# Reordering the step list that interleaves the projection pairs, HGRN2 heads, gate projections and attention heads

A Trainium2 kernel in Tile, reviewed for correctness before it was run.

## The reference

~~~python
import math
import jax, jax.numpy as jnp
from jax import lax
import numpy as np
D_MODEL = 1024
BATCH = 1
SEQ = 1024
DEPTH = 1
CHUNK = 64
Q_BLOCK = 128
A_HEADS = 8
A_HEAD_DIM = 64
A_WIDTH = A_HEADS * A_HEAD_DIM
B_EXPAND = 128
B_WIDTH = D_MODEL // 2
B_HEADS = B_WIDTH // B_EXPAND
B_DK = B_EXPAND
B_DV = B_WIDTH // B_HEADS
FFN_HIDDEN = int(math.ceil((8 * D_MODEL / 3) / 256) * 256)
ALPHA = (2 * DEPTH) ** 0.25
BETA = (8 * DEPTH) ** -0.25
LN_EPS = 1e-5
RMS_EPS = 1e-6
IN_WIDTHS = [A_WIDTH, A_WIDTH, A_WIDTH, A_HEADS,
             B_WIDTH, B_WIDTH, B_WIDTH, B_WIDTH,
             D_MODEL, D_MODEL]
IN_TOTAL = int(sum(IN_WIDTHS))
IN_SPLITS = [int(s) for s in np.cumsum(IN_WIDTHS)[:-1]]
kernel_name = "fox_hgrn2_gated_hybrid_deepnorm"
def layer_norm(x, g, b):
    xf = x.astype(jnp.float32)
    mu = jnp.mean(xf, axis=-1, keepdims=True)
    var = jnp.mean(jnp.square(xf - mu), axis=-1, keepdims=True)
    y = (xf - mu) * lax.rsqrt(var + LN_EPS) * g.astype(jnp.float32) + b.astype(jnp.float32)
    return y.astype(x.dtype)
def fox_attention(q, k, v, log_f):
    B, S, H, dh = q.shape
    nb = S // Q_BLOCK
    F = jnp.cumsum(log_f, axis=1).transpose(0, 2, 1)
    kh = k.transpose(0, 2, 1, 3)
    vh = v.transpose(0, 2, 1, 3)
    qb = q.reshape(B, nb, Q_BLOCK, H, dh).transpose(1, 0, 3, 2, 4)
    fq = F.reshape(B, H, nb, Q_BLOCK).transpose(2, 0, 1, 3)
    starts = jnp.arange(nb, dtype=jnp.int32) * Q_BLOCK
    key_pos = jnp.arange(S, dtype=jnp.int32)
    scale = dh ** -0.5
    def one_block(args):
        q_i, fq_i, start = args
        s = jnp.einsum('bhqd,bhkd->bhqk', q_i, kh).astype(jnp.float32) * scale
        s = s + fq_i[..., None] - F[:, :, None, :]
        q_pos = start + jnp.arange(Q_BLOCK, dtype=jnp.int32)
        causal = key_pos[None, :] <= q_pos[:, None]
        p = jax.nn.softmax(jnp.where(causal, s, -jnp.inf), axis=-1)
        return jnp.einsum('bhqk,bhkd->bhqd', p.astype(vh.dtype), vh)
    o = lax.map(one_block, (qb, fq, starts))
    return o.transpose(1, 0, 3, 2, 4).reshape(B, S, H * dh)
def hgrn2_chunkwise(q, k, v, log_f):
    B, S, H, dk = q.shape
    dv = v.shape[-1]
    nc = S // CHUNK
    def to_chunks(t):
        return t.reshape(B, nc, CHUNK, H, t.shape[-1]).transpose(1, 0, 3, 2, 4)
    qc, kc, vc, gc = to_chunks(q), to_chunks(k), to_chunks(v), to_chunks(log_f)
    incl = jnp.tril(jnp.ones((CHUNK, CHUNK), dtype=bool))
    def step(state, inp):
        q_i, k_i, v_i, g_i = inp
        b = jnp.cumsum(g_i, axis=2)
        o_inter = jnp.einsum('bhtd,bhde->bhte', q_i * jnp.exp(b), state)
        diff = b[:, :, :, None, :] - b[:, :, None, :, :]
        decay = jnp.exp(jnp.where(incl[None, None, :, :, None], diff, -jnp.inf))
        attn = jnp.einsum('bhtd,bhtsd,bhsd->bhts', q_i, decay, k_i)
        o_intra = jnp.einsum('bhts,bhse->bhte', attn, v_i)
        b_last = b[:, :, -1:, :]
        k_dec = k_i * jnp.exp(b_last - b)
        new_state = (jnp.exp(b_last[:, :, 0, :])[..., None] * state
                     + jnp.einsum('bhsd,bhse->bhde', k_dec, v_i))
        return new_state, o_inter + o_intra
    s0 = jnp.zeros((B, H, dk, dv), jnp.float32)
    _, o = lax.scan(step, s0, (qc, kc, vc, gc))
    return o.transpose(1, 0, 3, 2, 4).reshape(B, S, H, dv)
def hybrid_mixer(x, w_in, b_f, lb, norm_g, w_pa, w_pb, w_o):
    B, S, _ = x.shape
    proj = x @ w_in
    q_a, k_a, v_a, f_a, q_b, f_b, i_b, g_b, gate_a, gate_b = jnp.split(proj, IN_SPLITS, axis=-1)
    log_fa = jax.nn.log_sigmoid(f_a.astype(jnp.float32) + b_f.astype(jnp.float32))
    shp_a = (B, S, A_HEADS, A_HEAD_DIM)
    y_a = fox_attention(q_a.reshape(shp_a), k_a.reshape(shp_a), v_a.reshape(shp_a), log_fa)
    lbh = lb.astype(jnp.float32).reshape(B_HEADS, B_DK)
    f = lbh + (1.0 - lbh) * jax.nn.sigmoid(f_b.astype(jnp.float32).reshape(B, S, B_HEADS, B_DK))
    qh = jax.nn.silu(q_b.astype(jnp.float32)).reshape(B, S, B_HEADS, B_DK)
    vh = i_b.astype(jnp.float32).reshape(B, S, B_HEADS, B_DV)
    o_b = hgrn2_chunkwise(qh, 1.0 - f, vh, jnp.log(f))
    o_b = o_b * lax.rsqrt(jnp.mean(jnp.square(o_b), axis=-1, keepdims=True) + RMS_EPS)
    o_b = o_b * norm_g.astype(jnp.float32)
    y_b = (o_b.reshape(B, S, B_WIDTH) * jax.nn.sigmoid(g_b.astype(jnp.float32))).astype(x.dtype)
    p_a = y_a @ w_pa
    p_b = y_b @ w_pb
    merged = jax.nn.sigmoid(gate_a) * p_a + jax.nn.sigmoid(gate_b) * p_b
    return merged @ w_o
def swiglu_ffn(x, w_ff_in, w_ff_out):
    h = x @ w_ff_in
    u, g = jnp.split(h, 2, axis=-1)
    return (jax.nn.silu(g) * u) @ w_ff_out
def setup_inputs(seed: int = 0) -> dict:
    key = jax.random.key(seed)
    ks = jax.random.split(key, 16)
    f32 = jnp.float32
    x = jax.random.normal(ks[0], (BATCH, SEQ, D_MODEL), f32)
    col_scale = np.ones((IN_TOTAL,), np.float32)
    col_scale[2 * A_WIDTH:3 * A_WIDTH] = BETA
    v_b_start = 3 * A_WIDTH + A_HEADS + 2 * B_WIDTH
    col_scale[v_b_start:v_b_start + B_WIDTH] = BETA
    w_in = jax.random.normal(ks[1], (DEPTH, D_MODEL, IN_TOTAL), f32) * (D_MODEL ** -0.5) * jnp.asarray(col_scale)
    b_fgate = jnp.linspace(1.0, 5.0, A_HEADS, dtype=f32)[None, :] + 0.1 * jax.random.normal(ks[2], (DEPTH, A_HEADS), f32)
    hgrn_lb_logits = 0.1 * jax.random.normal(ks[3], (DEPTH, B_WIDTH), f32)
    hgrn_norm_g = 1.0 + 0.02 * jax.random.normal(ks[4], (DEPTH, B_DV), f32)
    w_branch_a = jax.random.normal(ks[5], (DEPTH, A_WIDTH, D_MODEL), f32) * (A_WIDTH ** -0.5) * BETA
    w_branch_b = jax.random.normal(ks[6], (DEPTH, B_WIDTH, D_MODEL), f32) * (B_WIDTH ** -0.5) * BETA
    w_out = jax.random.normal(ks[7], (DEPTH, D_MODEL, D_MODEL), f32) * (D_MODEL ** -0.5) * BETA
    ln1_g = 1.0 + 0.02 * jax.random.normal(ks[8], (DEPTH, D_MODEL), f32)
    ln1_b = 0.02 * jax.random.normal(ks[9], (DEPTH, D_MODEL), f32)
    w_ff_in = jax.random.normal(ks[10], (DEPTH, D_MODEL, 2 * FFN_HIDDEN), f32) * (D_MODEL ** -0.5)
    w_ff_out = jax.random.normal(ks[11], (DEPTH, FFN_HIDDEN, D_MODEL), f32) * (FFN_HIDDEN ** -0.5) * BETA
    ln2_g = 1.0 + 0.02 * jax.random.normal(ks[12], (DEPTH, D_MODEL), f32)
    ln2_b = 0.02 * jax.random.normal(ks[13], (DEPTH, D_MODEL), f32)
    return {"x": x, "w_in": w_in, "b_fgate": b_fgate, "hgrn_lb_logits": hgrn_lb_logits,
            "hgrn_norm_g": hgrn_norm_g, "w_branch_a": w_branch_a, "w_branch_b": w_branch_b,
            "w_out": w_out, "ln1_g": ln1_g, "ln1_b": ln1_b, "w_ff_in": w_ff_in,
            "w_ff_out": w_ff_out, "ln2_g": ln2_g, "ln2_b": ln2_b}
def reference(x, w_in, b_fgate, hgrn_lb_logits, hgrn_norm_g, w_branch_a, w_branch_b,
              w_out, ln1_g, ln1_b, w_ff_in, w_ff_out, ln2_g, ln2_b):
    sm = jax.nn.softmax(hgrn_lb_logits.astype(jnp.float32), axis=0)
    lower_bounds = jnp.cumsum(sm, axis=0) - sm[0:1]
    for l in range(DEPTH):
        mix = hybrid_mixer(x, w_in[l], b_fgate[l], lower_bounds[l], hgrn_norm_g[l],
                           w_branch_a[l], w_branch_b[l], w_out[l])
        x = layer_norm(ALPHA * x + mix, ln1_g[l], ln1_b[l])
        ffn = swiglu_ffn(x, w_ff_in[l], w_ff_out[l])
        x = layer_norm(ALPHA * x + ffn, ln2_g[l], ln2_b[l])
    return x
_drawn_inputs = setup_inputs
def setup_inputs(seed=0):
    import zlib
    import numpy as np
    out = dict(_drawn_inputs(seed))
    spreads = {}
    factors = {'hgrn_norm_g': 8.0, 'ln1_g': 2.883, 'ln1_b': 2.735, 'ln2_g': 2.888, 'ln2_b': 2.747}
    for name, (base, spread) in spreads.items():
        noise = np.random.default_rng([zlib.crc32(name.encode()), seed]).standard_normal(out[name].shape)
        drawn = base * np.exp(spread * noise) if base else spread * noise
        out[name] = __import__('jax').numpy.asarray(drawn.astype(out[name].dtype))
    for name, factor in factors.items():
        out[name] = (out[name] * factor).astype(out[name].dtype)
    return out
~~~

## The kernel before

This version passed the check below.

Parts that the change does not touch are left out, as marked.

~~~python
from contextlib import ExitStack
import numpy as np
import concourse.bass as bass
from concourse import mybir
from concourse._compat import with_exitstack
F32 = mybir.dt.float32
F32R = mybir.dt.float32r
BF16 = mybir.dt.bfloat16
U16 = mybir.dt.uint16
AF = mybir.ActivationFunctionType
ALU = mybir.AluOpType
PSUM = bass.MemoryType.PSUM
DRAM = bass.MemoryType.DRAM
P = 128
S = 1024
D = 1024
KC = D // P
NT = S // P
HA, DH = 8, 64
HB = 4
NB = 512
FF = 2816
CHUNKS = [[(0, n)] if n <= NB else [(0, n - w), (n - w, w)] for n, w in
          ((128, 0), (256, 0), (384, 0), (512, 0), (640, 256), (768, 256), (896, 384), (1024, 512))]
MERGE = {"g": "s"}
SPREAD = {"s": 2, "pt": 2, "pv": 1, "g": 1, "h": 2}
LOOSE = ("ps_s", "gt", "ps_h")
FIRST = 8
WARM = 7
ROUNDS = 36
ORDER = ("b10 00", "b11 01", "b20 21", "r0", "b12 02", "q0", "r1", "b13 03", "q1", "b22 23", "r2", "q2", "q3", "e0", "e1", "r3",
         "e2", "e3", "e4", "e5", "e6", "e7", "a0", "g0", "a1", "g1", "a2", "g2", "a3", "g3", "a4", "g4", "a5", "g5", "a6", "g6", "a7", "g7")
MARGIN = 1.06
SLACK = 400.0
SWITCH = 300.0
RING = 3
ALPHA = 2.0 ** 0.25
LN_EPS = 1e-5
RMS_EPS = 1e-6
LEVELS = (64, 32, 16, 8, 4, 2, 1)
MASKS = 1 + 4 * 62 + 64
BIG = 1e30
class Queue:
    def __init__(self, plan, engine, name):
        self.plan, self.engine, self.name = plan, engine, name
    def __getattr__(self, method):
        return lambda *args, **kw: self.plan.add(self, method, args, kw)
def o_bytes(ap):
    return ap.partition_size() * ap.free_size() * 4
class Plan:
    LAT = {"PE": 197.0, "ACT": 131.0, "DVE": 128.0, "POOL": 66.0, "SP": 2400.0}
    OWN = {"PE": 0.0, "ACT": 0.0, "DVE": 127.0, "POOL": 60.0, "SP": 2400.0}
    SOFT, LANDS, RATE = 950.0, 1050.0, 190.0
    SETS = {AF.Exp: 0, AF.Ln: 0, AF.Sigmoid: 1, AF.Silu: 2}
    def __init__(self, tc):
        self.tc = tc
        self.calls, self.tiles, self.log, self.first = [], {}, {}, {}
        self.queues, self.rank = {}, []
        self.early = 0
        self.lands = []
        self.loose = set()
        self.behind = ()
    def queue(self, name, engine):
        q = self.queues[name] = Queue(self, engine, name)
        return q
    def tile(self, pool, shape, dt, tag, name, bufs):
        t = pool.tile(shape, dt, tag=tag, name=name, bufs=bufs)
        self.tiles[t.tensor.name] = [tag, bufs, 0, 0.0]
        return t
    @staticmethod
    def box(ap):
        t = ap.tensor
        dims = ap.ap
        if str(ap.space).endswith(bass.MemoryType.DRAM):
            lo = ap.offset
            return t.name, (0, 1, lo, lo + 1 + sum(s * (n - 1) for s, n in dims))
        if str(ap.space).endswith(bass.MemoryType.PSUM):
            return t.name, (0, P, 0, 1 << 30)
        step = max(dims[0][0], 1)
        p0, lo = divmod(ap.offset, step)
        return t.name, (p0, p0 + dims[0][1], lo, lo + 1 + sum(s * (n - 1) for s, n in dims[1:]))
    def add(self, q, method, args, kw):
        outs, ins = [], []
        flat = list(args) + [v for k, v in kw.items() if k != "accum_out"]
        for i, v in enumerate(flat):
            if isinstance(v, bass.AP):
                (outs if i == 0 else ins).append(v)
        if "accum_out" in kw:
            outs.append(kw["accum_out"])
        if method == "copy_predicated" or "accum_op" in kw:
            ins.append(outs[0])
        n = len(self.calls)
        self.rank.append(n - self.early)
        pred = set(self.behind)
        names = set()
        for writes, aps in ((False, ins), (True, outs)):
            for ap in aps:
                name, b = self.box(ap)
                bank = str(ap.space).endswith(bass.MemoryType.PSUM)
                names.add(name)
                seen = self.log.setdefault(name, [])
                keep = []
                for e in seen:
                    m, w, c = e
                    hit = c[0] < b[1] and b[0] < c[1] and c[2] < b[3] and b[2] < c[3]
                    if hit and m != n and (w or writes or bank and self.calls[m][0] is not q):
                        pred.add(m)
                    if not (writes and m != n and b[0] <= c[0] and c[1] <= b[1] and b[2] <= c[2] and c[3] <= b[3]):
                        keep.append(e)
                keep.append((n, writes, b))
                self.log[name] = keep
        fresh = sorted(x for x in names if x in self.tiles)
        for name in fresh:
            self.tiles[name][2] += 1
            self.first.setdefault(name, n)
        both = sum(str(v.space).endswith("SB") and v.free_size() > 128 for v in ins) > 1
        self.lands.append(self.LANDS + o_bytes(outs[0]) / self.RATE if q.name == "POOL" and method == "dma_start" else 0.0)
        self.calls.append((q, method, args, kw, pred, names, fresh, self.cost(q.name, method, outs, ins, kw), both))
    def cost(self, eng, method, outs, ins, kw):
        o = outs[0]
        n = o.free_size()
        psum = any(str(a.space).endswith(bass.MemoryType.PSUM) for a in ins)
        if eng == "PE":
            dt = ins[0].dtype
            if method == "transpose":
                return 109.0
            if dt == F32:
                return 2 * max(112.0, n / 1.2 + 2)
            return n / 2.4 + 13.4 if n > 128 else 111.0
        if eng == "ACT":
            d = n / 1.2 + (52 if psum else 94) + 95 * (o.partition_size() == DH)
            if "accum_out" in kw:
                d += 93
            return d + 93 * sum(isinstance(kw.get(x), bass.AP) for x in ("scale", "bias"))
        if eng == "DVE":
            scal = sum(1 for a in ins if a.free_size() == 1 and n > 1)
            two = method in ("tensor_scalar", "tensor_copy") and not psum
            if method == "reciprocal":
                return 90.0
            if method == "tensor_tensor_scan":
                return n * 2.1 + 69
            if method == "copy_predicated":
                return n * 1.3 + 69
            if method == "bn_stats":
                n = ins[0].free_size()
            return n * (0.5208 if two else 1.0417) + 69 + 61 * min(scal, 2)
        if eng == "POOL":
            if method == "dma_start":
                return self.SOFT
            if method == "tensor_tensor" and kw.get("op") == ALU.pow:
                return 500 + 260 * n
            if method == "tensor_scalar":
                return n * 0.833 + 244
            return n * 2.35
        near = ins[0] if str(o.space).endswith(bass.MemoryType.DRAM) else o
        rate = 235.0 if near.partition_size() == DH else 220.0 if ins[0].ap[0][0] == 0 else 350.0
        return float(o.nbytes()) / rate
    def kind(self, call):
        return next((self.SETS.get(x) for x in call[2] if isinstance(x, AF)), None)
    def schedule(self, slack, wait):
        calls = self.calls
        tiles = {k: list(v) for k, v in self.tiles.items()}
        users = [[] for _ in calls]
        left = []
        for i, c in enumerate(calls):
            left.append(len(c[4]))
            for m in c[4]:
                users[m].append(i)
        ready = [0.0] * len(calls)
        self.took, self.after, self.users = [0.0] * len(calls), [], users
        gave = {}
        avail = {q: [] for q in self.queues}
        free = {q: 600.0 for q in self.queues}
        dma_free = 0.0
        ring = [0.0] * RING
        under_way = [0.0] * 8
        fifo, slots = {}, {}
        for name, i in sorted(self.first.items(), key=lambda kv: (self.turn[kv[1]], kv[1])):
            tag, bufs = self.tiles[name][:2]
            fifo.setdefault(tag, []).append(name)
            slots.setdefault(tag, [(0.0, "")] * bufs)
        head = dict.fromkeys(fifo, 0)
        for tag in fifo:
            fifo[tag].reverse()
        held = set()
        table = None
        order = {q: [] for q in self.queues}
        for i, c in enumerate(calls):
            if not left[i]:
                avail[c[0].name].append(i)
        done = 0
        self.times = [0.0] * len(calls)
        while done < len(calls):
            best = None
            for q, av in avail.items():
                for i in av:
                    t = max(free[q], ready[i])
                    ok = True
                    need = {}
                    for name in calls[i][6]:
                        if name in held:
                            continue
                        tag = self.tiles[name][0]
                        k = need.get(tag, 0)
                        if tag not in LOOSE and name not in self.loose and (len(fifo[tag]) <= k or fifo[tag][-1 - k] != name):
                            ok = False
                            break
                        if len(slots[tag]) <= k:
                            ok = False
                            break
                        t = max(t, sorted(slots[tag])[k][0] + 60)
                        need[tag] = k + 1
                    if not ok:
                        continue
                    if self.lands[i]:
                        t = max(t, ring[-RING])
                    if q == "SP":
                        t = max(t, under_way[-8])
                    if q == "ACT":
                        kind = self.kind(calls[i])
                        if kind is not None and kind != table:
                            t += wait
                    if best is None or (t, self.rank[i]) < best[:2]:
                        best = (t, self.rank[i], i, q)
            if best is None:
                raise RuntimeError("no call can be placed")
            t, _, i, q = best
            c = calls[i]
            avail[q].remove(i)
            d = c[7] * (1 if q in ("PE", "SP") else MARGIN)
            if q == "DVE" and c[8]:
                d += 0.7 * min(d, max(0.0, free["POOL"] - t))
# ... lines 233 to 361 left out
def trunk(ctx: ExitStack, tc, a: dict, out: bass.AP):
# ... lines 363 to 366 left out
    cst = ctx.enter_context(tc.tile_pool(name="cst", bufs=1))
    root = ctx.enter_context(tc.tile_pool(name="root", bufs=1))
    ps = ctx.enter_context(tc.tile_pool(name="ps", bufs=1, space=PSUM))
    dram = ctx.enter_context(tc.tile_pool(name="dram", bufs=1, space=DRAM))
    BUFS = {"x": 5, "v": 1, "m": 1, "qk": 6, "kb": 4, "pf": 4, "hl": 2, "ph": 4, "tt": 4, "gt": 2,
            "wr0": 1, "wr1": 1, "wh0": 2, "wh1": 2, "wl0": 2, "wl1": 2}
    BANKS = dict(SPREAD)
    for t in MERGE:
        BANKS["s"] += BANKS[t]
    ALL = tuple(t for t, n in sorted(SPREAD.items()) for _ in range(n))
    def bank(tag, name):
        tag = MERGE.get(tag, tag)
        return plan.tile(ps, [P, NB], F32, "ps_" + tag, name, BANKS[tag])
    def take(tag, shape, name, dt=F32):
        return plan.tile(root, [P] + shape, dt, tag, name, BUFS[tag])
# ... lines 382 to 385 left out
    def small(shape, name, bufs=4, tag=None):
        return plan.tile(cst, shape, F32, "c_" + (tag or name), name, bufs)
    def keep(shape, name, dt=F32, tag=None):
        return plan.tile(cst, shape, dt, "k_" + (tag or name), name, 1)
    def const(name, shape, dt=F32, tag=None):
        t = plan.tile(cst, shape, dt, "k_" + (tag or name), name, 1)
# ... lines 392 to 465 left out
    xa = take("m", [KC, NB], "xa_r")
    b11 = block(0, 0, ("kb", "kb"), "b11")
    b21 = block(1, 0, ("pf", "pf"), "b21")
    ring = [0]
# ... lines 470 to 474 left out
    def v_mul(p, T, o, first, outer=False):
        more = {} if first else {"skip_group_check": True}
        A = vops[p]
        for t, c in ((t, c) for t in range(4) for c in range(4)) if not outer else ((t, c) for c in range(4) for t in range(4)):
            mm3(o[t], A[0][c][:, blk(t)], A[1][c][:, blk(t)], T[0][c], T[1][c], first and c == 0, c == 3, more)
    for k, b, A, p, o in ((0, b11, A11, "p1", vx), (1, b21, A12, "p2", vy)):
        T = stationary4("v" + p)
# ... lines 482 to 498 left out
        v_mul(p, T, o, True, p == "p1")
    b12 = block(0, 1, ("qk", "qk"), "b12")
    b22 = block(1, 1, ("qk", "qk"), "b22")
    load(b12)
    load(b22)
    box1 = take("x", [4, S], "box1")
    plan.loose.add(box1.tensor.name)
# ... lines 506 to 513 left out
    for t in range(4):
        act.copy(p1v[t], vx[t])
    T1, T2, T4, T3 = rows(b12), rows(b22), rows(b21), rows(b11)
    for dst, x, y in ((T1, T1, T3), (T2, T2, T1), (T4, T4, T2)):
        for c in range(4):
            dve.tensor_sub(dst[c], x[c], y[c])
    split4(A22, a22)
    def product(p, src, o, first):
        T = stationary4("v" + p)
# ... lines 523 to 529 left out
    nf_d = dram.tile([HA, S], F32, name="nf_d")
    def forget_gates():
        LO, NC = 32, KC + 4
# ... lines 533 to 539 left out
        f_d = dram.tile([HA, S], F32, name="f_d")
# ... lines 541 to 551 left out
        BH = NT * HA
# ... lines 553 to 569 left out
    def forget_sums(nf, fz):
        BH = NT * HA
# ... lines 572 to 608 left out
    for c in range(4):
        dve.tensor_sub(a22[c], f(A12[0][c]), a22[c])
        dve.tensor_add(a22[c], a22[c], f(A12[1][c]))
        split(vops["p3"][0][c], vops["p3"][1][c], a22[c])
    b22 = block(1, 1, ("hl", "hl"), "b22_2")
    load(b22)
    product("p3", rows(b22), vy, False)
    for t in range(4):
        dve.tensor_add(p1v[t], vx[t], p1v[t])
# ... lines 618 to 623 left out
    ya_d = dram.tile([4, 2, 2, DH, S], F32, name="ya_d")
    v_d = dram.tile([HA, P, NT, 2, DH], F32, name="v_d")
# ... lines 626 to 629 left out
    qk_d = dram.tile([4, 4, P, S], F32, name="qk_d")
# ... lines 631 to 642 left out
    b_d = dram.tile([3, HB, P, S], F32, name="b_d")
    def slot(box, i):
        return box[:, i, :].rearrange("p (c t) -> p c t", t=P)
    def mul(name, n, src, o, first):
        lane = lanes[0]
        lanes[0] ^= 1
        T = [take(f"w{x}{lane}", [4, P], f"T{name}{n}{x}", F32R) for x in "hl"]
# ... lines 650 to 655 left out
    def strassen_pair(name, srcs, raws, banks, perm, put):
        for src, t in zip(srcs, raws):
            sync.dma_start(t, src)
        b11, b12, b21, b22 = quarters(*raws)
        p1, p5 = (half("ph", f"{name}_{i}") for i in ("p1", "p5"))
        oa, ob = (bank(t, f"{name}_{t}") for t in banks)
        def pv(o):
            return o.rearrange("p (j c t) -> p c j t", c=2, t=P) if perm else o
        def sv(t):
            return t.rearrange("p (c j t) -> p c j t", c=2, t=P) if perm else t
        mul(name, "p1", b11, oa, True)
        act.copy(sv(p1), pv(oa))
        dve.tensor_sub(b12, b12, b11)
        mul(name, "p2", b21, ob, True)
        dve.tensor_add(sv(p1), pv(ob), sv(p1))
        put(0, 0, p1, sv)
        t2 = take("tt", [4, P], f"w{name}_t2")
        dve.tensor_sub(t2, b22, b12)
        mul(name, "p6", t2, oa, False)
        u2 = half("tt", f"{name}_u2")
        act.copy(sv(u2), pv(oa))
        mul(name, "p5", b12, ob, True)
        dve.tensor_sub(b11, t2, b11)
        mul(name, "p7", b11, oa, False)
        act.copy(sv(p5), pv(oa))
        dve.tensor_add(sv(p5), pv(ob), sv(p5))
# ... lines 682 to 684 left out
        put(0, 1, pv(oa), sv)
        mul(name, "p3", b22, ob, False)
        dve.tensor_add(sv(u2), pv(ob), sv(u2))
        put(1, 0, u2, sv)
# ... lines 689 to 724 left out
    gate_d = dram.tile([2, KC, P, S], F32, name="gate_d")
    part_d = dram.tile([KC, 2, P, NB], F32, name="part_d")
    def gate_early(n, u, tag):
        sync.dma_start(u, a["w_g"][divmod(2 * n + 1, KC)])
        b12, b22 = u[:, :4], u[:, 4:]
        dve.tensor_sub(b12, b22, b12)
        for k, (p, src) in enumerate((("p3", b22), ("p7", b12))):
            o = bank(tag, f"ge{n}_{k}")
            mul(f"ge{n}", p, src, o, True)
# ... lines 734 to 736 left out
    def gate_late(n, raws, banks):
        at = [divmod(2 * n + j, KC) for j in range(2)]
        name = f"gl{n}"
        for j in range(2):
            sync.dma_start(raws[j], a["w_g"][at[j]])
        b11, b12, b21, b22 = quarters(*raws)
        oa, ob = (bank(t, f"{name}_{t}") for t in banks)
        def store(j, hf, t):
            i, fb = at[j]
            sync.dma_start(gate_d[i, fb, :, hs(hf)], t)
        (p1, x), (p3, p7) = ((t[:, 0], t[:, 1]) for t in (take("qk", [2, NB], f"{name}_{i}") for i in "ab"))
        mul(name, "p1", b11, oa, True)
        act.copy(p1, oa)
        dve.tensor_sub(b12, b12, b11)
        mul(name, "p2", b21, ob, True)
        dve.tensor_add(p1, ob, p1)
        store(0, 0, p1)
        dve.tensor_sub(b22, b22, b12)
        mul(name, "p6", b22, oa, False)
        act.copy(x, oa)
        mul(name, "p5", b12, ob, True)
        dve.tensor_add(x, ob, x)
        for k, t in enumerate((p3, p7)):
# ... lines 760 to 763 left out
        store(1, 1, x)
        dve.tensor_sub(b21, b21, b22)
        mul(name, "p4", b21, oa, False)
        dve.tensor_add(p7, oa, p7)
        store(0, 1, p7)
    def qk_load(h):
        p, i = divmod(h, 2)
        me = slice(i * DH, (i + 1) * DH)
        q2, k2, kl = full("qk", f"q2_{h}", F32R), full("kb", f"k2_{h}", F32R), full("kb", f"kl_{h}", F32R)
        for t, ns in ((q2, (0, 1)), (k2, (2, 2)), (kl, (3, 3))):
            for j, n in enumerate(ns):
                sync.dma_start(f(t)[j * DH:(j + 1) * DH], qk_d[p, n, me])
        return q2, k2, kl
    def attention(h):
        p, i = divmod(h, 2)
        if True:
            plan.behind = tuple(scored[:max(h - 1, 0)][-1:])
            q2, k2, kl = qk_load(h)
            plan.behind = ()
            r = 2 - 2 * (h % 2)
# ... lines 784 to 791 left out
            for qb in range(NT):
# ... lines 793 to 802 left out
                for ci, (c0, w) in enumerate(CHUNKS[qb]):
                    sc = bank("s", f"s{h}_{qb}_{ci}")
                    mm(sc[:, :w], q2[:, blk(qb)], k2[:, c0:c0 + w], start=True, stop=False)
                    mm(sc[:, :w], q2[:, blk(qb)], kl[:, c0:c0 + w], start=False, stop=True)
                    tail = min(w, 2 * P) if c0 + w == n else 0
                    for o, m in ((0, w - tail), (w - tail, tail)):
# ... lines 809 to 855 left out
    yb_d = dram.tile([4, P, S], F32, name="yb_d")
# ... lines 857 to 979 left out
    pairs = 0
    for step in ORDER:
        kind, n = step[0], int(step[1])
        if kind in "bq":
# ... lines 984 to 999 left out
    ZTAGS = ["kb"] * 4 + ["hl"] * 2 + ["qk"] * 2
    YTAGS = ["qk"] * 4 + ["pf"] * 4
# ... lines 1002 to 1020 left out
    CYC = ("g", "h", "s", "s", "s")
# ... lines 1022 to 1071 left out
    BC = (("s", "h", "s"), ("s", "h", "s"))
    for n in range(KC // 2):
        raw = raw_load(a["w_p"][0, n], [2, 4, P], f"wp0_{n}", n % 2)
        b11, b21, b12, b22 = raw[:, 0, :2], raw[:, 0, 2:], raw[:, 1, :2], raw[:, 1, 2:]
        ta, tb = (take("tt", [4, P], f"tp{x}_{n}") for x in "ab")
        T1, T2, T3, T4 = ta[:, :2], ta[:, 2:], tb[:, :2], tb[:, 2:]
        wa = half_split(raw[:, 0], 0, f"wpa_{n}")
        dve.tensor_sub(T1, b12, b11)
        dve.tensor_sub(T2, b22, T1)
        wb = half_split(ta, 1, f"wpb_{n}")
        dve.tensor_sub(T3, b22, b12)
        dve.tensor_sub(T4, b21, T2)
        wc = half_split(tb, 0, f"wpc_{n}")
        wd = half_split(b22, 1, f"wpd_{n}")
        oa, ob, oc = (bank(t, f"pps0_{n}{x}") for t, x in zip(BC[n % 2], "abc"))
        def mul(o, w, k, op, first):
# ... lines 1088 to 1172 left out
    WT = (("pf", "pf"), ("pf", "pf"), ("qk", "qk"))
# ... lines 1174 to 1204 left out
    SA, SB = ([bank(t, f"o{n}_{i}") for i, t in enumerate(tags)] for n, tags in
# ... lines 1206 to 1221 left out
    def normalise(t):
# ... lines 1223 to 1236 left out
        if t < 4:
            r1, r2 = (by4(half("gt", f"r{i}_{t}")) for i in range(2))
        else:
            r1, r2 = (by4(x) for x in (half(("ph", "tt")[t % 2], f"r1_{t}"), r2s[t // 2 - 2][:, t % 2, :]))
        for g, r in enumerate((r1, r2)):
            tp = bank("pt", f"x1t{t}_{g}")
            for c in range(4):
# ... lines 1244 to 1249 left out
        if t < 4:
            return
        late.append((s_, r1, r2))
        if t < NT - 1:
            first_sums(*late[-1], t)
            next_sums(*late[-1])
    def first_sums(s_, r1, r2, t):
        s1 = by4(half("gt", f"s1r{t}"))
        dve.tensor_add(s1, r1, r2)
        split(S1[0][:, :, s_], S1[1][:, :, s_], s1)
    def next_sums(s_, r1, r2):
        dve.tensor_sub(r1, f(X11[0])[:, :, s_], r1)
        dve.tensor_add(r1, r1, f(X11[1])[:, :, s_])
        dve.tensor_sub(r2, r2, r1)
    r2s = None
    w = wo_T("p1")
# ... lines 1266 to 1303 left out
    FC = FF // P
    NP = FC // 2
    a_d = dram.tile([7, NP, P, NB], F32, name="a_d")
# ... lines 1307 to 1312 left out
    TSLOTS = ("qk", "qk", "qk", "qk", "wr0", "wr1")
# ... lines 1314 to 1328 left out
    class Chunk:
# ... lines 1330 to 1338 left out
        def sums(self, *names):
            g, u = self.g, self.u
            b11, b12, b21, b22 = g[:, :4], u[:, :4], g[:, 4:], u[:, 4:]
            for n in names:
                self.r[n] = take("tt", [4, P], f"t{n}_{self.c}")
                x, y = {"1": (b12, b11), "2": (b22, self.r.get("1")), "3": (b22, b12), "4": (b21, self.r.get("2"))}[n]
                dve.tensor_sub(self.r[n], x, y)
        def T(self, n, apart=False):
# ... lines 1347 to 1350 left out
    OPS = {"p1": X11, "p2": X12, "p4": X22}
# ... lines 1352 to 1356 left out
    def mul(k, n, o, first, apart=False):
        product(o, k.T(n, apart), OPS[n], first)
    def activations(c, a0, a1):
        ars[c] = (a0, a1)
        if c % 2:
            j = c // 2
# ... lines 1363 to 1371 left out
    e_d = dram.tile([FIRST, 2, P, NB], F32, name="e_d")
    def first_half(cs):
# ... lines 1374 to 1377 left out
        for n, nm in enumerate(("p1", "p2")):
            for c in cs:
                T = stationary(gs[c][:, 4 * n:4 * n + 4], f"Te{nm}_{c}", True)
# ... lines 1381 to 1400 left out
    def chunk(k):
# ... lines 1402 to 1423 left out
        act.activation(p1, p1, AF.Silu)
        a0, a1 = ring(f"ar{c}_0"), ring(f"ar{c}_1")
        dve.tensor_mul(a1, u3, p1)
        dve.tensor_add(u2, kc, u2)
        dve.tensor_mul(a0, u2, sl)
        activations(c, a0, a1)
    first_sums(*late[-1], NT - 1)
    summed = len(plan.calls) - 1
# ... lines 1432 to 1453 left out
    S2 = OPS["p6"] = operand("x", "xs2")
    for s_, r1, r2 in late:
        split(S2[0][:, :, s_], S2[1][:, :, s_], r2)
    for k, o in zip(ks, banks):
        mul(k, "p6", o[1], True)
        k.u2 = half("ph", f"u2_{k.c}")
        dve.tensor_add(k.u2, o[1], k.p1)
    for s_, r1, r2 in late:
        split(S3[0][:, :, s_], S3[1][:, :, s_], r1)
    for k, o in zip(ks, banks):
        k.sums("3")
        mul(k, "p7", o[1], False)
    T3s = [k.T("p3") for k in ks]
    S4 = OPS["p3"] = operand("x", "xs4")
    for s_, r1, r2 in late:
        dve.tensor_sub(r2, f(X12[0])[:, :, s_], r2)
        dve.tensor_add(r2, r2, f(X12[1])[:, :, s_])
        split(S4[0][:, :, s_], S4[1][:, :, s_], r2)
    for k, o, T in zip(ks, banks, T3s):
        u3 = ring(f"u3_{k.c}")
# ... lines 1474 to 1477 left out
        dve.tensor_mul(u3, u3, k.p1)
        k.a1 = u3
    for k, o, T in zip(ks, banks, T3s):
        product(o[2], T, S4, False)
        dve.tensor_add(k.u2, o[2], k.u2)
        a0 = ring(f"ar{k.c}_0")
        dve.tensor_mul(a0, k.u2, k.sl)
        activations(k.c, a0, k.a1)
    for c in range(2, FC):
        if c in (14, 17):
# ... lines 1488 to 1496 left out
    GR = [(i, min(2, NP - i)) for i in range(0, NP, 2)]
    chain = [take(tag, [4, 2, NB], f"chain{i}") for i, tag in enumerate("vm")]
    turns["x"] = 0
    B = {"11": 0, "12": 1, "21": 2, "22": 3}
# ... lines 1501 to 1525 left out
    XS = ("x",) * 5
# ... lines 1527 to 1586 left out
def _constants():
# ... lines 1588 to 1590 left out
    causal = np.tile(np.concatenate([causal, causal.T], axis=1), (1, NT // 2))
    lmask = np.zeros((P, 2, MASKS), np.uint16)
    for L in LEVELS:
        nw = 64 // L
        for c in range(2):
# ... lines 1596 to 1598 left out
            else:
                lmask[:, c, 4 * nw - 7:8 * nw - 7] = np.tile(m, 4)
# ... lines 1601 to 1651 left out
def kernel(**inputs):
# ... lines 1653 to 1657 left out
    for name, v in {**_layout(**inputs), **_constants()}.items():
        arrays["in_" + name] = v
        args[name] = nc.dram_tensor("in_" + name, v.shape, mybir.dt.from_np(v.dtype), kind="ExternalInput").ap()
    out = nc.dram_tensor("out_y", (S, D), F32, kind="ExternalOutput").ap()
# ... lines 1662 to 1666 left out
~~~

## The change

The `ORDER` string list decides in which sequence the trunk adds its middle phase to the plan: Strassen projection pairs (`b`, `q`), recurrent heads (`r`), the early and late halves of the gate projections (`e`, `g`) and the attention heads (`a`). The new sequence brings the `b` pair "b20 21" forward and places `q0` to `q2` and the last `b` pairs between the recurrent heads. It issues attention heads closer together and leaves more late gate blocks for after the last head. Arithmetic, tiles and buffer counts stay the same; the aim is a shorter schedule with better filled engines.

~~~diff
--- before.py
+++ after.py
@@ -27,10 +27,10 @@
 LOOSE = ("ps_s", "gt", "ps_h")
 FIRST = 8
 WARM = 7
 ROUNDS = 36
-ORDER = ("b10 00", "b11 01", "b20 21", "r0", "b12 02", "q0", "r1", "b13 03", "q1", "b22 23", "r2", "q2", "q3", "e0", "e1", "r3",
-         "e2", "e3", "e4", "e5", "e6", "e7", "a0", "g0", "a1", "g1", "a2", "g2", "a3", "g3", "a4", "g4", "a5", "g5", "a6", "g6", "a7", "g7")
+ORDER = ("b10 00", "b20 21", "b11 01", "r0", "q0", "b12 02", "r1", "b22 23", "q1", "r2", "b13 03", "q2", "e0", "r3", "q3", "e1",
+         "e2", "e3", "e4", "e5", "e6", "e7", "a0", "a1", "g0", "a2", "a3", "g1", "a4", "g2", "a5", "a6", "g3", "a7", "g4", "g5", "g6", "g7")
 MARGIN = 1.06
 SLACK = 400.0
 SWITCH = 300.0
 RING = 3
~~~

## The check

The check is the build for the chip, then a run in the instruction-level simulator with its race detector on. The run must end, and the outputs must be finite and agree with the reference within bounds. The ways it can end:

A. it passes
B. a data race: two accesses to the same memory (SBUF, PSUM or DRAM) that nothing orders, a PSUM bank conflict among them
C. a semaphore race: a wait that different increments can meet, or an increment or clear that is not ordered with a wait and can change what the wait sees
D. deadlock or hang: instructions wait on each other for ever, whether the build finds the cycle, the simulator stops, or the run times out
E. NaN or inf turns up in an output or on the way
F. wrong values: finite, but they differ from the reference by more than the check allows
G. a read of memory that was never written or still holds another tile's data, or an access out of bounds
H. the build refuses the kernel: no space, an operand or instruction that the hardware rules do not allow, or a check of the builder such as low-precision accumulation
I. the chip stops the program with an error

## The review, before the run

Only `ORDER` changes. What can break is the step set, producer before consumer, slots and banks under the new interleaving, and state that depends on position.

**Step set.** Old and new lists both hold six `b` pairs (10 00, 11 01, 20 21, 12 02, 13 03, 22 23), r0-r3, q0-q3, e0-e7, a0-a7 and g0-g7, 38 steps. Nothing is lost or doubled, so every slice of `b_d`, `qk_d`, `part_d` and `gate_d` that was written before is still written.

**Producers before consumers.** `Plan.add` records dependencies in program order. A reader added before its writer would therefore get no edge and read unwritten DRAM.
- r0 follows b10 00 and b20 21. r1 follows b11 01 and the same b20 21.
- r2 follows b12 02 and b22 23. r3 follows b13 03, which now comes after r2 but still before r3.
- `qk_load` reads `qk_d[p, n, me]` with `p = h // 2`. All four `q` steps precede a0.
- e0-e7 precede a0, so every partial is stored before its `gate_late`. Each `g` step still follows its `e`.
- `v_d` and `nf_d` are declared before the loop. They are presumably filled before it too, and no `a` step moves ahead of any `b`, `q` or `r`.

**Attention heads.** `plan.behind = tuple(scored[:max(h - 1, 0)][-1:])` picks the score of head h-2. Heads still run 0 to 7, so the index is right. Each head takes one `qk` and two `kb` tiles. With `kb` at 4, two adjacent heads (a0 a1, a2 a3, a5 a6) fit, and the third waits behind head h-2.

**Weight lanes.** `lanes[0] ^= 1` flips once per `mul`. The counts are 7 per pair, 2 per `gate_early` and 5 per `gate_late`, so the loop total keeps its parity. A given product may move between lanes 0 and 1, but `BUFS` gives both lanes equal slots (wr 1, wh 2, wl 2).

**Hold and wait over PSUM.** The new tail g4 g5 g6 g7 runs four late gates in a row. `ps_s` and `ps_h` are in `LOOSE`, so later gates could take `oa` banks while an earlier one still needs `ob`.
- The weight tiles are not loose. If g4 starts on lane 0, lane 1 serves g4 p2, g4 p5, then g5 p1.
- With two `wh1` slots, g5 p1 cannot load until g4 p2 has released its weights. By then g4 already holds `ob`, which closes that cycle.
- The same reasoning covers consecutive `b` and `q` pairs.

**Non-loose tags.** They are granted in the order of `self.turn`. If that follows program order, a younger tile cannot overtake an older one. If no call fits, `schedule` raises "no call can be placed", so a bad order would show at build time.

**PSUM accumulation.** `strassen_pair` and `gate_late` open `oa` with `first` True and continue in the same bank tile; `ob` is opened with `first` True at p2 and again at p5, and only p3 of `strassen_pair` continues in it. `bank` allocates a whole `[P, NB]` fp32 bank. Per the Trainium skill's PSUM page, a start flag clears the written-bits of a bank within the written quadrants. Two live groups never share a bank here, so interleaving cannot clear another sum.

**Races.** `box` treats any PSUM access as the whole bank, and Tile adds semaphores from its own tracking. No manual semaphore appears in the code shown.

**Numerics and space.** Operands and the order inside each sum are the same. Pools, tags and shapes are the same.

**Least trusted place.** The loop body under `if kind in "bq":` is not shown, and it uses the counter `pairs`. The pair index changes for six of the ten pairs:
- b20 goes 2→1, b11 goes 1→2, q0 goes 4→3, b12 goes 3→4, b22 goes 7→5 and b13 goes 5→7.
- The first four change parity.

If `pairs` only alternates raw tags or banks, this is harmless. A greedy dead end over the loose tags, or tags held across r2 and r3 now that b13 03 lies between them, is the remaining risk.

Chances: A 0.80, B 0.03, C 0.01, D 0.08, E 0.01, F 0.03, G 0.02, H 0.02, I 0.00.

Forecast: A

## The result

The version passed the check. It also gave the right result on a Trainium2 chip.

## An earlier try

An earlier version of this change produced NaN or inf:

~~~text
NonfiniteError: b_d_188 has 65536 nan elements, 100%
~~~

From that version to this one:

~~~diff
--- before.py
+++ after.py
@@ -22,20 +22,20 @@
 FF = 2816
 CHUNKS = [[(0, n)] if n <= NB else [(0, n - w), (n - w, w)] for n, w in
           ((128, 0), (256, 0), (384, 0), (512, 0), (640, 256), (768, 256), (896, 384), (1024, 512))]
 MERGE = {"g": "s"}
 SPREAD = {"s": 2, "pt": 2, "pv": 1, "g": 1, "h": 2}
 LOOSE = ("ps_s", "gt", "ps_h")
 FIRST = 8
 WARM = 7
 ROUNDS = 36
-ORDER = ("b10 00", "b11 01", "b20 21", "r0", "q0", "b12 02", "r1", "q1", "b13 03", "r2", "b22 23", "q2", "r3", "e0", "q3", "e1",
-         "e2", "e3", "e4", "e5", "e6", "e7", "a0", "a1", "g0", "a2", "g1", "a3", "a4", "g2", "a5", "g3", "a6", "a7", "g4", "g5", "g6", "g7")
+ORDER = ("b10 00", "b20 21", "b11 01", "r0", "q0", "b12 02", "r1", "b22 23", "q1", "r2", "b13 03", "q2", "e0", "r3", "q3", "e1",
+         "e2", "e3", "e4", "e5", "e6", "e7", "a0", "a1", "g0", "a2", "a3", "g1", "a4", "g2", "a5", "a6", "g3", "a7", "g4", "g5", "g6", "g7")
 MARGIN = 1.06
 SLACK = 400.0
 SWITCH = 300.0
 RING = 3
 ALPHA = 2.0 ** 0.25
 LN_EPS = 1e-5
 RMS_EPS = 1e-6
 LEVELS = (64, 32, 16, 8, 4, 2, 1)
 MASKS = 1 + 4 * 62 + 64
~~~

## Why

Only the order in which steps are added to the plan changes. That order carries meaning, because `Plan.add` finds dependencies by looking back at calls already logged: `if hit and m != n and (w or writes or bank and self.calls[m][0] is not q):`. A read added after its write gets an edge from the write. A read added before its write gets none, and the later write is instead ordered behind the read.

**Recurrent heads and `b_d`.** This is the riskiest place, and the earlier try decides it.
- The buffer is `b_d = dram.tile([3, HB, P, S], F32, name="b_d")`. The labels read as kind and head, so "b22 23" fills kind 2 of heads 2 and 3.
- In the earlier try r2 stood before "b22 23", after "b12 02" had supplied the other two slices of head 2. The other heads had all their producers: r0 after b10, 00 and 20, r1 after 11, 01 and 21, and r3 after 13, 03 and 23.
- That run ended with `b_d_188 has 65536 nan elements, 100%`. The simulator fills unwritten memory with NaN, so a fully NaN access to `b_d` points to a read of a part not yet written; 65536 elements are half of one `[P, S]` slice.
- In this version the sequence is "r1", "b22 23", "q1", "r2", "b13 03", and later "r3". Each head again follows its three slices. "b13 03" now comes after r2, which does not need it, and before r3, which does.

The slip is one list position. No race or deadlock need appear, because the misplaced read is properly ordered, only on the wrong side of the write.

**Attention heads.** `qk_load` reads `qk_d[p, n, me]`. All four `q` steps precede a0. A `q` moved behind its head would break in the same way (not run).

**Gate halves.** Each `e` step stands before the `g` step of the same number. A `g` ahead of its `e` would leave the late half without its partials (not run).

**Slots.** A head takes one `qk` and two `kb` tiles, and `"kb": 4` holds two heads, so "a0", "a1" fit together. Later heads are tied to the head two back by `plan.behind = tuple(scored[:max(h - 1, 0)][-1:])`, and the heads still run 0 to 7.

**The tail g4 to g7.** `gate_late` shows five products: p1, p2, p6, p5, p4. Lanes alternate, so p2 and p5 of g4 share a lane with p1 of g5. With two slots per `wh` tag, granted in program order if `self.turn` follows it (its setting is not printed), p1 of g5 gets its weights only after p2 of g4 has used its own. By then g4 has written `ob`, so g5 cannot take a bank that g4 still needs in order to start p2.

**Pair counter.** The position of six pairs changes, four of them in parity if `pairs` counts pairs one by one. The pass shows this does no harm.

**Not settled.** The body of the `r` steps is not printed, so which read raised the NaN is inferred from the labels and the message. The earlier try also placed "b11 01", "b20 21", "q1", "b13 03", "e0", "r3" and the a/g tail differently, so the runs do not isolate the move of "b22 23" ahead of r2; counting producers does. No run shows how close the slot use comes to a dead end, and no times are shown.

## On a chip

The version also gave the right result on a Trainium2 chip, so little about correctness is left open beyond timings which that run did not meet. The simulator marks unwritten memory with NaN; whether a chip run of the earlier order would have shown NaN or finite stale data from DRAM is shown by nothing here.

## The review in hindsight

The forecast was right. The deciding step was the producer table: "r2 follows b12 02 and b22 23. r3 follows b13 03, which now comes after r2 but still before r3." Its first sentence is the condition that the earlier try broke. The sentence before it, that a reader added before its writer would "get no edge and read unwritten DRAM", names the mechanism behind that NaN.

The lane argument for g4 to g7 counted slots instead of trusting the order, and the list of changed pair positions is correct.

One count goes beyond the print: "7 per pair" includes a product that the printed part of `strassen_pair` does not show, where six `mul` calls appear. The conclusion does not rest on it, since any fixed count per step gives the same total in any order.

"tags held across r2 and r3" and a dead end over loose tags were fairly left as remaining risk, since the lines that would close them are not printed. The run closed them.

## What to carry to other kernels

When a change only reorders steps that are recorded in program order, list for each step the slices it reads and check that every producer stands earlier in the new list. A tracker that looks back turns a misplaced read into an ordered read of unwritten memory, so neither a race report nor a deadlock need appear; here the earlier order showed NaN. After that, recount slots per tag and alternating lanes wherever steps of one kind have become neighbours.
